# A change to a kernel

A Trainium2 kernel in raw Bass. Each change is traced through the code before it is run; then its result is given, and at the end why.

## The inputs

From the reference program:

~~~python
D_MODEL = 1024
BATCH = 1
SEQ = 512
DEPTH = 1
CHUNK = 64
Q_BLOCK = 128
SB_HEADS = 8
SB_HD = 64
SB_DIM = SB_HEADS * SB_HD
ML_HEADS = 4
ML_HD = 128
ML_DIM = ML_HEADS * ML_HD
CONV_W = 4
MEM_LEN = 256
MEM_HEADS = 4
MEM_HD = 128
MEM_DIM = MEM_HEADS * MEM_HD
N_BRANCH = 3
N_KEYS = 128
N_EXPERTS = N_KEYS * N_KEYS
PEER_HEADS = 8
PEER_QDIM = 256
PEER_HALF = PEER_QDIM // 2
PEER_TOPK = 16
PEER_BLOCK = 128
EPS = 1e-6
IN_COLS = 3 * SB_DIM + 3 * ML_DIM + 2 * ML_HEADS + ML_DIM + MEM_DIM + N_BRANCH * D_MODEL
kernel_name = "hybrid_stickbreak_mlstm_memxattn_peer"
_drawn_inputs = setup_inputs
def setup_inputs(seed: int = 0) -> dict:
    key = jax.random.key(seed)
    ks = jax.random.split(key, 26)
    def nrm(k, shape, scale):
        return jax.random.normal(k, shape, jnp.float32) * scale
    L = DEPTH
    return {
        "x": nrm(ks[0], (BATCH, SEQ, D_MODEL), 1.0),
        "mem": nrm(ks[1], (BATCH, MEM_LEN, D_MODEL), 1.0),
        "g_mix": 1.0 + nrm(ks[2], (L, D_MODEL), 0.1),
        "w_in": nrm(ks[3], (L, D_MODEL, IN_COLS), D_MODEL ** -0.5),
        "b_igate": nrm(ks[4], (L, ML_HEADS), 0.1),
        "b_fgate": 3.0 + nrm(ks[5], (L, ML_HEADS), 0.5),
        "conv_w": nrm(ks[6], (L, CONV_W, 2 * ML_DIM), 0.5),
        "conv_b": nrm(ks[7], (L, 2 * ML_DIM), 0.02),
        "ml_norm_g": 1.0 + nrm(ks[8], (L, ML_HD), 0.1),
        "mem_norm_g": 1.0 + nrm(ks[9], (L, D_MODEL), 0.1),
        "w_mem_kv": nrm(ks[10], (L, D_MODEL, 2 * MEM_DIM), D_MODEL ** -0.5),
        "q_norm_g": 1.0 + nrm(ks[11], (L, MEM_HD), 0.1),
        "k_norm_g": 1.0 + nrm(ks[12], (L, MEM_HD), 0.1),
        "w_sb_o": nrm(ks[13], (L, SB_DIM, D_MODEL), SB_DIM ** -0.5),
        "w_ml_o": nrm(ks[14], (L, ML_DIM, D_MODEL), ML_DIM ** -0.5),
        "w_mem_o": nrm(ks[15], (L, MEM_DIM, D_MODEL), MEM_DIM ** -0.5),
        "b_gate": nrm(ks[16], (L, N_BRANCH * D_MODEL), 0.1),
        "w_out": nrm(ks[17], (L, D_MODEL, D_MODEL), D_MODEL ** -0.5),
        "g_ffn": 1.0 + nrm(ks[18], (L, D_MODEL), 0.1),
        "w_peer_q": nrm(ks[19], (L, D_MODEL, PEER_HEADS * PEER_QDIM), D_MODEL ** -0.5),
        "peer_k1": nrm(ks[20], (L, PEER_HEADS, N_KEYS, PEER_HALF), PEER_HALF ** -0.5),
        "peer_k2": nrm(ks[21], (L, PEER_HEADS, N_KEYS, PEER_HALF), PEER_HALF ** -0.5),
        "peer_u": nrm(ks[22], (L, N_EXPERTS, D_MODEL), D_MODEL ** -0.5),
        "peer_v": nrm(ks[23], (L, N_EXPERTS, D_MODEL), 0.5),
    }
def setup_inputs(seed=0):
    import zlib
    import numpy as np
    out = dict(_drawn_inputs(seed))
    spreads = {}
    factors = {'b_igate': 64.0, 'conv_b': 3.348, 'q_norm_g': 3.16, 'k_norm_g': 3.259}
    for name, (base, spread) in spreads.items():
        noise = np.random.default_rng([zlib.crc32(name.encode()), seed]).standard_normal(out[name].shape)
        drawn = base * np.exp(spread * noise) if base else spread * noise
        out[name] = __import__('jax').numpy.asarray(drawn.astype(out[name].dtype))
    for name, factor in factors.items():
        out[name] = (out[name] * factor).astype(out[name].dtype)
    return out
~~~

## The kernel

This version passes the check below. Parts that the changes do not touch are left out, as marked.

~~~python
from contextlib import ExitStack
import concourse.bass as bass
import numpy as np
from concourse import mybir
F32 = mybir.dt.float32
F32R = mybir.dt.float32r
BF16 = mybir.dt.bfloat16
U32 = mybir.dt.uint32
ALU = mybir.AluOpType
ACT = mybir.ActivationFunctionType
AX = mybir.AxisListType
P = 128
T = 512
TT = T // P
D = 1024
KD = D // P
# ... lines 17 to 21 left out
HD = 128
BANK = 512
# ... lines 24 to 38 left out
RING, N_PRE = 0, NKEYS
# ... lines 40 to 44 left out
SPREAD = 128.0
KEEP = 1.0 - 1.0 / SPREAD
I_T, I_IF, I_N, I_KV, I_G, I_BR, I_OUT, I_PQ = 4, 20, 21, 37, 41, 65, 77, 85
# ... lines 48 to 54 left out
DVE_LOW = (0, 1, I_IF + 1) + tuple(I_KV + d for d in (1, 3, 5, 7)) + (I_PQ - 1,)
# ... lines 56 to 78 left out
C_MIX, C_MEM, C_FFN, C_BGATE, C_CONVW, C_CONVB, C_MLG, C_QG, C_KG, NCOLS = 0, 8, 16, 24, 48, 80, 88, 89, 90, 91
def at_least(eng, sem, value):
    if isinstance(value, int) and value <= 0:
        return
    eng.wait_ge(sem, value)
def build(nc, A, out, gates_dram, pre_dram, acts_dram):
    ctx = ExitStack()
    with ctx:
        def sb(name, cols, dt=F32, rows=P):
            return ctx.enter_context(nc.sbuf_tensor(name, [rows, cols], dt))
        def sem(name):
            return ctx.enter_context(nc.semaphore(name))
        ident = sb("ident", P)
        neg_tri = sb("neg_tri", P)
        neg_ones = sb("neg_ones", P)
        iota_top = sb("iota_top", TOPK)
# ... lines 95 to 100 stand in the diff
        rstd = sb("rstd", 64)
        key_cols = sb("key_cols", 32)
        den = sb("den", 32)
        STORE = 52240
        place = {}
        def carve(name, at, size, dt=F32):
            assert at + size <= STORE, (name, at + size)
            with ExitStack() as held:
                if at:
                    held.enter_context(nc.sbuf_tensor("before_" + name, [P, at], F32))
                place[name] = held.enter_context(nc.sbuf_tensor(name, [P, size], dt))
            return place[name][:, :]
# ... lines 113 to 155 left out
        gate_s = carve("gate_s", 45072, 4096)
        merged_r = carve_r("merged_r", 30720, 8192)
        h_res = carve("h_res", 0, 4096)
# ... lines 159 to 166 stand in the diff
        act_stage = carve("act_stage", 34816, 2048)
        qryT = carve("qryT", 26624, 2048)
        keysT = carve("keysT", 28672, 2048)
# ... lines 170 to 186 left out
        xs3 = xs.rearrange("p (t d) -> p t d", d=D)
        mems3 = mems.rearrange("p (t d) -> p t d", d=D)
# ... lines 189 to 191 left out
        mr4 = parts(memT_r, KD, MEM)
        gr4 = parts(merged_r, KD, T)
        hr4 = parts(hT_r, KD, T)
# ... lines 195 to 200 stand in the diff
        wx4 = w_x.rearrange("p (s w c) -> p s w c", s=2, w=2)
        projT3 = projT.rearrange("p (g t) -> p g t", t=T)
        projR3 = projT_r.rearrange("p (g t) -> p g t", t=T)
# ... lines 204 to 231 left out
        S_X, S_Q, S_K, S_ML, S_H = 0, 6, 22, 30, 46
# ... lines 233 to 250 left out
        vr = vraw.rearrange("p (s c) -> p s c", c=D)
# ... lines 252 to 265 left out
        def bank(b, n=1):
            return ps[:, b * BANK:(b + n) * BANK]
        def block_bank(k):
            return bank(k + 1 if k < KD - 2 else k - 5)
# ... lines 270 to 278 left out
        def slot_of(n):
            if isinstance(n, int) and 2 <= n < 4:
                return wy4[:, n - 2]
            return wx4[:, n - I_PQ] if isinstance(n, int) and I_PQ <= n < I_PQ + 2 else wr4[:, n % 2]
# ... lines 283 to 285 left out
        row_out, row_in, if_in = sem("row_out"), sem("row_in"), sem("if_in")
# ... lines 287 to 300 left out
        h_scaled_act, h_factors = sem("h_scaled_act"), sem("h_factors")
        proj_out, n_out, pq_out, h_out, out_tile = sem("proj_out"), sem("n_out"), sem("pq_out"), sem("h_out"), sem("out_tile")
# ... lines 303 to 305 left out
        y_hi, y_lo, m_hi, m_lo = sem("y_hi"), sem("y_lo"), sem("m_hi"), sem("m_lo")
# ... lines 307 to 320 left out
        qkT_done, qkT_out = sem("qkT_done"), sem("qkT_out")
        ms_ready, mmax_ready, mexp_ready, mp_ready, mpT_done, mpT_out, my_done, my_out = (
            sem("ms_ready"), sem("mmax_ready"), sem("mexp_ready"), sem("mp_ready"), sem("mpT_done"),
# ... lines 324 to 329 stand in the diff
        oh_ready, e2_ready, gate_done, gate_out = sem("oh_ready"), sem("e2_ready"), sem("gate_done"), sem("gate_out")
        block_stored = [sem(f"block_stored{s}") for s in range(2)]
        act_stored = [sem(f"act_stored{s}") for s in range(4)]
# ... lines 333 to 348 left out
        def wait_low_u(eng, n):
            if isinstance(n, int) and n < N_TOP:
                at_least(eng, u_lo, n + 1)
# ... lines 352 to 355 left out
        def _(pool):
# ... lines 357 to 359 left out
            pool.memset(eps_col[:, :], EPS).then_inc(const_set, 1)
# ... lines 361 to 377 left out
            def low_ws(base, count):
                def four(o, m):
                    for q in range(m):
# ... lines 381 to 383 left out
                        pool.tensor_tensor(wr4[:, n % 2, 1, :], raw3[:, n % 4, :], wr4[:, n % 2, 0, :].bitcast(F32),
                                           ALU.subtract).then_inc(w_lo_ready, 1)
# ... lines 386 to 390 left out
            def low_one(n):
                pool.tensor_tensor(slot_of(n)[:, 1, :], raw3[:, n % 4, :], slot_of(n)[:, 0, :].bitcast(F32),
                                   ALU.subtract).then_inc(w_lo_ready, 1)
            for side in range(2):
                for k in range(KD):
                    n = side * KD + k
                    pool.wait_ge(xT_hi, n + 1)
                    pool.tensor_scalar(x_scaled[:, n, :], side_of(xr4[:, 0], k, side).bitcast(F32), SPREAD - 1.0, 1.0,
                                       ALU.mult, ALU.mult).then_inc(x_far, 1)
            for n in range(2, 6):
                pool.wait_ge(w_hi_ready, n)
                at_least(pool, item_done, n - 3)
# ... lines 403 to 406 left out
                low_ws(n, 1)
            low_ws(I_G + GATES_IN_KV, 14)
            for h in range(MLH):
# ... lines 410 to 418 stand in the diff
                pool.tensor_tensor(s_[:, 1, :], raw3[:, n % 4, :], s_[:, 0, :].bitcast(F32),
                                   ALU.subtract).then_inc(w_lo_ready, 1)
            low_ws(I_PQ + 4, ITEMS - I_PQ - 4)
# ... lines 422 to 424 left out
            for n in range(N_TOP):
                pool.wait_ge(u_hi, n + 1)
                pool.tensor_tensor(u2[n % 4][:, 1, :], u_raw[n % 4], u2[n % 4][:, 0, :].bitcast(F32),
                                   ALU.subtract).then_inc(u_lo, 1)
        @block.sync
        def _(sp):
# ... lines 431 to 437 left out
            sp.dma_start(cols[:, :], A["cols"]).then_inc(params_in, 16)
# ... lines 439 to 450 left out
            load_item(4, 0)
            load_item(5, 1)
            sp.wait_ge(rstd_made, 1)
# ... lines 454 to 461 stand in the diff
                for s in range(4):
                    load_item(i * 4 + s, s, 1 - I_T, 3)
            sp.wait_ge(rows_made, 1)
            sp.dma_start(acts_dram[0, 0:4, :], r_max).then_inc(row_out, 16)
            loaded = I_KV - 1
            for m in range(24):
                while loaded <= gate_at(m) + 4:
# ... lines 469 to 475 stand in the diff
                    sp.wait_ge(s_ready, MLH)
                    sp.dma_start(xa3, A["x"].rearrange("(t p) d -> p t d", p=P)).then_inc(xa_in, 16)
                sp.wait_ge(pre_out, m + 1)
# ... lines 479 to 483 left out
            def load_pre(p):
                at_least(sp, br_used if p < 8 else gated, 2 * p - (6 if p < 8 else 14))
                sp.dma_start(gate_s3[:, p % 4, :], pre_dram[p]).then_inc(pre_back[p % 4], 16)
            for p in range(4):
                load_pre(p)
# ... lines 489 to 496 stand in the diff
                        load_item(i * 4 + (I_OUT + s), (I_OUT + s) % 4, 1, made_by_dve)
            load_items(I_OUT, I_PQ, MIX_LOW)
            for n in range(I_PQ, I_PQ + 4):
                load_item(n, n % 4)
            sp.wait_ge(h_out, 2 * TT)
            sp.dma_start(keysT3, A["keysT"]).then_inc(keys_in, 16)
            load_items(I_PQ + 4, ITEMS, len(DVE_LOW))
# ... lines 504 to 507 left out
            def load_v(n, s):
                at_least(sp, v_lo, n - 3)
# ... lines 510 to 514 left out
            def load_g(c, s):
                at_least(sp, w_full, (c - 1) * CH)
                for b in range(0, NBLK, NBLK // 2):
                    part_of_g(c, s, b)
            def load_act(n, s):
                at_least(sp, w_full, n - 3)
                sp.dma_start(ai3[:, s, :], acts_dram[n]).then_inc(act_back[s], 16)
# ... lines 522 to 527 left out
            def spill(n, s):
                sp.wait_ge(gelu_done, n + 1)
                sp.dma_start(acts_dram[n], as3[:, s, :]).then_inc(act_stored[s], 16)
# ... lines 531 to 581 left out
            for t in range(TT - 1):
                sp.wait_ge(flushed, t + 1)
                sp.dma_start(out[t * P:(t + 1) * P, :], h3[:, t, :]).then_inc(stored, 16)
            for h in range(2):
                c_ = slice(h * BANK, (h + 1) * BANK)
                sp.wait_ge(flushed, TT + h)
                sp.dma_start(out[(TT - 1) * P:TT * P, c_], h3[:, TT - 1, c_]).then_inc(stored, 16)
            sp.wait_ge(stored, 16 * (TT + 1))
        @block.tensor
        def _(pe):
# ... lines 592 to 750 left out
            def half(h):
# ... lines 752 to 851 left out
            for h in range(NH):
# ... lines 853 to 866 left out
                at_least(pe, my_out, h)
# ... lines 868 to 871 left out
            def branch(b):
                pe.wait_ge(y_hi, b + 1)
                for i in range(4):
# ... lines 875 to 879 left out
                    for w in range(2):
                        if w:
                            take_item(b * 4 + n, MIX_LOW)
                            if i == 0:
                                pe.wait_ge(y_lo, b + 1)
# ... lines 885 to 896 left out
            for b in range(2):
                pe.wait_ge(m_lo, 2 + 2 * b)
                for j in range(4):
                    n = I_OUT + 4 * b + j
                    if n < I_PQ - 2:
                        n_item(n, n % 2, j, 4 * b, gr4, TT, made=(m_hi, m_lo) if b == 0 else (None, None))
            def out_part(j, t, high_done=None):
                n = I_OUT + 4 + j
                for w in range(2):
                    for k in range(2):
                        ins = pe.matmul(bank(4 + t), gr4[:, w, 2 * j + k, t * P:(t + 1) * P],
                                        wr4[:, n % 2, w, k * BANK:(k + 1) * BANK],
# ... lines 909 to 912 left out
            take_item(I_PQ - 2)
            out_part(2, 0)
            out_part(2, 1)
            take_item(I_PQ - 1)
# ... lines 917 to 921 left out
            out_part(3, 3, hi_used).then_inc(item_done, 1)
            def turn_block(t, k):
                ins = turn(block_bank(k)[:, t * P:(t + 1) * P], hs3[:, t, k * P:(k + 1) * P])
# ... lines 925 to 940 stand in the diff
                pe.wait_ge(pq_out, g + 1)
                at_least(pe, score_out, g - 1)
                for t in range(TT):
# ... lines 944 to 947 left out
            def query_part(n, w, k):
                return pe.matmul(bank(query_bank(n)), wx4[:, n, w, k * P:(k + 1) * P], hr4[:, w, k, :],
                                 start=k + w == 0, stop=k == KD - 1 and w == 1, skip_group_check=True)
            high_ready(I_PQ + 1)
            for k in range(KD):
                if 2 <= k < 4:
                    pe.wait_ge(hT_out, k - 1)
                    for t in range(TT):
                        turn_block(t, KD - 4 + k)
                pe.wait_ge(hT_hi, k + 1)
# ... lines 958 to 961 left out
                if k == 2:
                    take_item(I_PQ)
                if k >= 2:
                    pe.wait_ge(hT_out, k - 1)
                    query_part(0, 1, k - 2)
            pe.wait_ge(hT_out, KD)
            query_part(0, 1, KD - 2)
            query_part(0, 1, KD - 1).then_inc(item_done, 1)
            take_item(I_PQ + 1)
# ... lines 971 to 973 left out
            for n in range(1, 4):
                if n > 1:
                    t_item(I_PQ + n, I_PQ + n, query_bank(n), hr4)
# ... lines 977 to 980 left out
            for n in range(4, 16):
                pe.wait_ge(pq_out, n - 3)
                t_item(I_PQ + n, I_PQ + n, query_bank(n), hr4)
# ... lines 984 to 986 left out
            def turn_lists(t):
                pe.wait_ge(list_ready, t + 1)
                at_least(pe, list_out, t)
# ... lines 990 to 992 left out
            def up(n, s, first=0, last=16):
                for i in range(first, last):
                    k, w = i // 2, i % 2
                    if i == 0:
                        wait_low_u(pe, n)
                        at_least(pe, gelu_done, n - 1)
# ... lines 999 to 1017 left out
            pe.wait_ge(hT_out, KD)
# ... lines 1019 to 1070 left out
        def _(act):
            steps = [0]
            def link(ins):
                steps[0] += 1
                ins.then_inc(act_step, 1)
                act.wait_ge(act_step, steps[0])
# ... lines 1077 to 1079 left out
            for dst, src in ((tri_r, neg_tri[:, :]), (ones_r, neg_ones[:, :]), (ident_bf, ident[:, :]), (mask_bf, mask)):
                act.activation(dst, src, ACT.Copy).then_inc(sb_consts, 1)
# ... lines 1082 to 1087 left out
            def high_w(n, q, back=2):
# ... lines 1089 to 1092 left out
                act.activation(slot_of(n)[:, 0, :], raw3[:, q, :], ACT.Copy, scale=KEEP).then_inc(w_hi_ready, 1)
            def high_x(k, side):
                act.wait_ge(turned, side * KD + k // 2 * 2 + 2)
                act.activation(side_of(xr4[:, 0], k, side), x_part(k, side), ACT.Copy,
                               scale=cols[:, C_MIX + k:C_MIX + k + 1]).then_inc(xT_hi, 1)
# ... lines 1098 to 1101 left out
            act.activation(wr4[:, 1, 0, :], raw3[:, 1, :], ACT.Copy, scale=KEEP).then_inc(w_one_hi, 1)
# ... lines 1103 to 1109 left out
            act.activation(roots[:, 0:TT], sums[:, 0:TT], ACT.Sqrt, bias=eps_col[:, :],
                           scale=1.0 / D).then_inc(rooted, 1)
            high_w(3, 3, back=4)
            def mem_high(k):
                act.wait_ge(turned, 2 * KD + k + 2)
                for i in (k, k + 1):
                    act.activation(mr4[:, 0, i, :], mem_part(i), ACT.Copy,
                                   scale=cols[:, C_MEM + i:C_MEM + i + 1]).then_inc(memT_hi, 1)
                for i in (k, k + 1):
                    act.wait_ge(memT_hi, i + 1)
                    act.activation(mem_scaled[:, i, :], mr4[:, 0, i, :].bitcast(F32), ACT.Copy,
                                   scale=SPREAD - 1.0).then_inc(mem_far, 1)
# ... lines 1122 to 1128 left out
            act.activation(roots[:, TT:S_Q], sums[:, TT:S_Q], ACT.Sqrt, bias=eps_col[:, :],
                           scale=1.0 / D).then_inc(rooted, 1)
# ... lines 1131 to 1160 left out
            act.activation(roots[:, S_Q:S_ML], sums[:, S_Q:S_ML], ACT.Sqrt, bias=eps_col[:, :],
                           scale=1.0 / HD).then_inc(qk_rooted, 1)
# ... lines 1163 to 1174 left out
            def hi_part(h):
                act.wait_ge(keep_ready, h + 1)
                act.activation(lkr[0][h % 2], lk[h % 2], ACT.Copy).then_inc(keep_hi, 1)
# ... lines 1178 to 1184 left out
            def split_high(h):
                act.activation(projR3[:, h, :], projT3[:, 8 + h, :], ACT.Copy, scale=1.0 / SPREAD).then_inc(ml_split_hi, 1)
                act.activation(projR3[:, 4 + h, :], projT3[:, 12 + h, :], ACT.Copy, scale=KEEP).then_inc(ml_split_hi, 1)
            act.wait_ge(silu_done, 8)
            act.preload_act_table_set("natural_log_exp_and_others")
            for p in range(PAIRS):
# ... lines 1191 to 1198 left out
                if p == 0:
                    act.wait_ge(rows_made, 1)
                    act.activation(r_m, r_m, ACT.Exp, scale=-1.0).then_inc(thr_made, 1)
                if p < PAIRS - 1:
                    split_high(p)
            for h in range(MLH):
                act.wait_ge(d_ready, h + 1)
                act.activation(ew[h], ew[h], ACT.Exp, scale=-1.0).then_inc(e_ready, 1)
# ... lines 1207 to 1212 left out
            for h in range(NH):
                act.wait_ge(qkT_done, h + 1)
                act.activation(mem_qT3[:, h, :], bank(h), ACT.Copy, scale=qg_scaled[:, 0:1]).then_inc(qkT_out, 1)
            act.wait_ge(qkT_done, NH + 1)
            act.activation(mem_kT, bank(4, 2), ACT.Copy, scale=cols[:, C_KG:C_KG + 1]).then_inc(qkT_out, 1)
            act.wait_ge(ml_squared, 1)
            act.activation(roots[:, S_ML:S_H], sums[:, S_ML:S_H], ACT.Sqrt, bias=eps_col[:, :],
                           scale=1.0 / HD).then_inc(ml_factors, 1)
            act.wait_ge(y_out, PAIRS)
            act.activation(y_r[:, 0:2048], y_sbT, ACT.Copy, scale=1.0 / SPREAD).then_inc(y_hi, 1)
            high_ws(I_G + 23)
            def mem_exp(h):
                act.wait_ge(mmax_ready, h + 1)
                at_least(act, mpT_done, h - 1)
                for t in range(TT):
                    at = (h % 2) * 2 * BANK + t * MEM
# ... lines 1229 to 1235 left out
            for h in range(NH):
                act.wait_ge(mpT_done, h + 1)
                at_least(act, my_done, h - 1)
                act.activation(probsT[:, h % 2, :, :], bank(4, 2).rearrange("p (m t) -> p m t", t=T),
                               ACT.Copy).then_inc(mpT_out, 1)
                if h + 2 < NH:
                    mem_exp(h + 2)
                elif h == 2:
                    for q in range(MLH):
                        act.wait_ge(mlT_done, q + 1)
                        act.activation(yT[1][:, q, :], bank(q), ACT.Copy,
                                       scale=cols[:, C_MLG:C_MLG + 1]).then_inc(mlT_out, 1)
            high_ws(I_G + 25)
            act.wait_ge(mlT_out, MLH)
            act.activation(y_r[:, 4096:6144], y_mlT, ACT.Copy, scale=1.0 / SPREAD).then_inc(y_hi, 1)
            high_w(I_BR + 2, (I_BR + 2) % 4)
            act.wait_ge(my_out, NH)
            act.wait_ge(y_lo, 1)
            act.activation(y_r[:, 8192:10240], y_memT, ACT.Copy, scale=1.0 / SPREAD).then_inc(y_hi, 1)
            def gate_of(p):
                act.wait_ge(pre_back[p % 4], p // 4 * 16 + 16)
                for e in range(2):
                    pre = gate_s3[:, p % 4, e * T:(e + 1) * T]
                    b_ = C_BGATE + 2 * p + e
                    ins = act.activation(pre, pre, ACT.Sigmoid, bias=cols[:, b_:b_ + 1])
                ins.then_inc(sig_done, 1)
            def merged_hi(q):
                act.wait_ge(br_used, 18 + 2 * q)
                act.activation(merged_r[:, q * D:(q + 1) * D], bank(2 * q, 2), ACT.Copy,
                               scale=1.0 / SPREAD).then_inc(m_hi, 1)
# ... lines 1266 to 1275 left out
            merged_hi(3)
            def square_h(b, t):
                c_ = S_H + 4 * (1 - b) + t
# ... lines 1279 to 1284 stand in the diff
                link(square_h(0, t))
            high_ws(I_PQ - 1)
            link(square_h(0, 2))
# ... lines 1288 to 1315 stand in the diff
                act.wait_ge(score_done, g + 1)
                at_least(act, score_used, g + 1 - SCORE_SLOTS)
                act.activation(sc3[:, g % SCORE_SLOTS, :], bank(4 + s % 2), ACT.Copy).then_inc(score_out, 1)
            def high_u(n, s):
                act.wait_ge(u_in[s], (n - s) * 4 + 16 if isinstance(n, int) else n * 4 + (16 - 4 * s))
                at_least(act, u_done, n - 3)
                act.activation(u2[s][:, 0, :], u_raw[s], ACT.Copy, scale=KEEP).then_inc(u_hi, 1)
            def query(n):
                act.wait_ge(item_done, I_PQ + n + 1)
                at_least(act, score_done, n - 3)
                act.activation(qryT3[:, n % 4, :], bank(query_bank(n)), ACT.Copy).then_inc(pq_out, 1)
                if 2 <= n < 14:
                    high_w(I_PQ + n + 2, (I_PQ + n + 2) % 4)
# ... lines 1329 to 1352 left out
            def gate_copy(g, i):
                act.wait_ge(gate_done, g + 1)
                act.activation(stage4[:, i // 4 % 2, :, (i % 4) * GT:(i % 4 + 1) * GT],
                               bank(2 + 2 * (i % 4 % 3), 2).rearrange("p (q k) -> p k q", k=NKEYS),
                               ACT.Copy).then_inc(gate_out, 1)
            def gate_blocks(j):
                for b in range(4):
                    at_least(act, block_stored[b % 2], j * 32 + (b // 2) * 16)
# ... lines 1361 to 1375 left out
            def prepare(n, s):
                act.wait_ge(v_in[s], (n - s) * 4 + 16 if isinstance(n, int) else n * 4 + (16 - 4 * s))
                at_least(act, down_done, n - 3)
                act.activation(v2[s][:, 0, :], vr[:, s, :], ACT.Copy, scale=KEEP).then_inc(v_hi, 1)
                act.wait_ge(w_full, n + 1)
                act.activation(w2[:, s, 0, :], wf[:, s % 2, :], ACT.Copy, scale=1.0 / SPREAD).then_inc(w_hi, 1)
# ... lines 1382 to 1395 left out
        def _(dve):
            steps = [0]
            def link(ins):
                steps[0] += 1
                ins.then_inc(dve_step, 1)
                dve.wait_ge(dve_step, steps[0])
            dve.wait_ge(const_made, 4)
            dve.tensor_tensor(rest_r, neg_ones[:, :], neg_tri[:, :], ALU.subtract).then_inc(sb_consts, 1)
            def low_w(n):
                dve.wait_ge(w_hi_ready, max(n, 1))
                at_least(dve, item_done, n - 1)
                dve.tensor_tensor(wr4[:, n % 2, 1, :], raw3[:, n % 4, :], wr4[:, n % 2, 0, :].bitcast(F32),
# ... lines 1408 to 1413 stand in the diff
                                     op0=ALU.mult, op1=ALU.mult, accum_out=sums[:, 0:1]).then_inc(squared, 1)
            dve.wait_ge(w_in[0], 16)
            dve.tensor_scalar(wr4[:, 0, 0, :], raw3[:, 0, :], KEEP, None, ALU.mult).then_inc(w_hi_ready, 1)
            low_w(0)
            def x_low(k, side):
# ... lines 1419 to 1421 left out
                dve.scalar_tensor_tensor(out=side_of(xr4[:, 1], k, side), in0=x_part(k, side), scalar=key_cols[:, k:k + 1],
                                         in1=x_scaled[:, n, :], op0=ALU.mult, op1=ALU.subtract).then_inc(xT_out, 1)
            def mem_low(k):
                dve.wait_ge(mem_far, k + 1)
                dve.scalar_tensor_tensor(out=mr4[:, 1, k, :], in0=mem_part(k), scalar=key_cols[:, KD + k:KD + k + 1],
                                         in1=mem_scaled[:, k, :], op0=ALU.mult, op1=ALU.subtract).then_inc(memT_out, 1)
# ... lines 1428 to 1430 left out
            dve.tensor_tensor(wr4[:, 1, 1, :], raw3[:, 1, :], wr4[:, 1, 0, :].bitcast(F32), ALU.subtract).then_inc(w_lo_dve, 1)
# ... lines 1432 to 1434 left out
            dve.reciprocal(rstd[:, 0:TT], roots[:, 0:TT]).then_inc(rstd_made, 1)
            for k in range(4):
                mem_low(k)
            def take_keys():
                dve.wait_ge(rooted, 2)
                link(dve.reciprocal(rstd[:, TT:S_Q], roots[:, TT:S_Q]))
                dve.wait_ge(item_done, K_AT[3] + 1)
                for t in range(MT):
                    dve.tensor_scalar(mem_k3[:, t, :], bank(6 + t), rstd[:, TT + t:TT + t + 1], None,
                                      ALU.mult).then_inc(k_out, 1)
            def square_keys():
                dve.wait_ge(k_out, MT)
                link(dve.tensor_tensor(qk_squares[:, 2048:3072], mem_k, mem_k, ALU.mult))
                dve.tensor_reduce(sums[:, S_K:S_ML], qk_squares[:, 2048:3072].rearrange("p (g c) -> p g c", c=HD), AX.X,
                                  ALU.add).then_inc(qk_squared, 1)
            dve.wait_ge(row_in, 16)
            link(dve.tensor_copy(rstd_b.rearrange("q (t p) -> q t p", p=P), rstd_p.rearrange("q (p t) -> q t p", p=P)))
            def conv(g):
                dve.wait_ge(proj_out, g + 1)
                at_least(dve, silu_done, g - 1)
                x_, y_ = projT3[:, 8 + g, :], conv_out[:, g % 2, :]
                w = [cols[:, C_CONVW + g * 4 + k:C_CONVW + g * 4 + k + 1] for k in range(4)]
                link(dve.tensor_scalar(y_, x_, w[3], cols[:, C_CONVB + g:C_CONVB + g + 1], ALU.mult, ALU.add))
                for k in range(3):
                    lag = 3 - k
                    ins = dve.scalar_tensor_tensor(out=y_[:, lag:T], in0=x_[:, 0:T - lag], scalar=w[k],
                                                   in1=y_[:, lag:T], op0=ALU.mult, op1=ALU.add)
# ... lines 1462 to 1493 left out
            dve.tensor_tensor(r_m, r_b, r_max, ALU.add).then_inc(rows_made, 1)
# ... lines 1495 to 1515 left out
            for m in range(3):
                take_gate(m)
                low_w(I_KV + 3 + 2 * m)
                if m == 0:
                    dve.wait_ge(n_out, 4 * TT)
                    link(dve.tensor_tensor(qk_squares[:, 0:2048], mem_q, mem_q, ALU.mult))
                    dve.tensor_reduce(sums[:, S_Q:S_K], qk_squares[:, 0:2048].rearrange("p (g c) -> p g c", c=HD), AX.X,
                                      ALU.add).then_inc(qk_squared, 1)
# ... lines 1524 to 1530 left out
            def norm_q():
# ... lines 1532 to 1534 left out
                dve.tensor_tensor(q_, q_, spread(rstd[:, S_Q:S_K], 16, HD), ALU.mult).then_inc(qk_normed, 1)
            def norm_k():
                k_ = mem_k.rearrange("p (g c) -> p g c", c=HD)
                dve.tensor_tensor(k_, k_, spread(rstd[:, S_K:S_ML], 8, HD), ALU.mult).then_inc(qk_normed, 1)
# ... lines 1539 to 1555 left out
            def low_part(h):
                dve.wait_ge(keep_hi, h + 1)
                dve.tensor_tensor(lkr[1][h % 2], lk[h % 2], lkr[0][h % 2].bitcast(F32), ALU.subtract).then_inc(keep_lo, 1)
            def take_y(p):
                dve.wait_ge(y_done, p + 1)
                dve.tensor_scalar(yT[0][:, p, :], bank(6), SPREAD, None, ALU.mult).then_inc(y_out, 1)
            def decay(h):
                if h == 0:
                    dve.wait_ge(row_in, 32)
# ... lines 1565 to 1571 left out
            def split_low(h):
                dve.wait_ge(ml_split_hi, 2 * h + 1)
                dve.scalar_tensor_tensor(out=projR3[:, 8 + h, :], in0=projR3[:, h, :].bitcast(F32), scalar=1.0 - SPREAD,
                                         in1=projT3[:, 8 + h, :], op0=ALU.mult, op1=ALU.add).then_inc(ml_split_lo, 1)
                dve.wait_ge(ml_split_hi, 2 * h + 2)
                dve.tensor_tensor(projR3[:, 12 + h, :], projT3[:, 12 + h, :], projR3[:, 4 + h, :].bitcast(F32),
                                  ALU.subtract).then_inc(ml_split_lo, 1)
# ... lines 1579 to 1641 left out
            dve.tensor_reduce(sums[:, S_ML:S_H], squares.rearrange("p (g c) -> p g c", c=HD), AX.X,
                              ALU.add).then_inc(ml_squared, 1)
# ... lines 1644 to 1666 left out
            def low_y(b):
                dve.wait_ge(y_hi, b + 1)
                dve.scalar_tensor_tensor(out=y_r[:, b * 4096 + 2048:(b + 1) * 4096],
                                         in0=y_r[:, b * 4096:b * 4096 + 2048].bitcast(F32), scalar=1.0 - SPREAD,
                                         in1=(y_sbT, y_mlT, y_memT)[b], op0=ALU.mult, op1=ALU.add).then_inc(y_lo, 1)
# ... lines 1672 to 1677 left out
            for h in range(NH):
# ... lines 1679 to 1685 left out
                dve.tensor_scalar(yT[2][:, h, :], bank(6), SPREAD, None, ALU.mult).then_inc(my_out, 1)
                if h + 2 < NH:
                    mem_share(h + 2)
            def gate_branch(b, i):
                dve.wait_ge(item_done, b * 4 + (I_BR + i + 1))
                dve.wait_ge(sig_done, b * 4 + (i + 1))
                for e in range(2):
                    g = 2 * i + e
                    dve.scalar_tensor_tensor(out=mergedT3[:, g, :] if b == 0 else bank(g), in0=bank(g), scalar=SPREAD,
# ... lines 1695 to 1698 left out
                for e in range(2):
# ... lines 1700 to 1702 left out
                    dve.tensor_tensor(m_ if b == 1 else bank(g), bank(g), m_, ALU.add).then_inc(br_used, 1)
            def merged_lo(q):
                dve.wait_ge(m_hi, q + 1)
                dve.scalar_tensor_tensor(out=merged_r[:, 4096 + q * D:4096 + (q + 1) * D],
                                         in0=merged_r[:, q * D:(q + 1) * D].bitcast(F32), scalar=1.0 - SPREAD,
                                         in1=bank(2 * q, 2), op0=ALU.mult, op1=ALU.add).then_inc(m_lo, 1)
            low_y(1)
            dve.wait_ge(y_lo, 2)
# ... lines 1711 to 1714 left out
                gate_branch(1, i)
            for i in (0, 2):
                gate_branch(2, i)
# ... lines 1718 to 1751 stand in the diff
            def add_last(t):
                if t < TT - 1:
                    dve.wait_ge(out_tile, t + 1)
# ... lines 1755 to 1777 stand in the diff
                    return x[:, g * width:(g + 1) * width]
                for g in range(n):
                    ins = dve.max(vals[g][:, 0:8], at(src, g))
# ... lines 1781 to 1796 left out
            def candidates(t):
# ... lines 1798 to 1800 left out
                link(dve.tensor_tensor(cand[:, t % 2 * 2048:(t % 2 + 1) * 2048].rearrange(
                    "p (h i j) -> p h i j", i=TOPK, j=TOPK),
                                       v_[:, :, 0, :].unsqueeze(3).broadcast_to([P, PH, TOPK, TOPK]),
                                       v_[:, :, 1, :].unsqueeze(2).broadcast_to([P, PH, TOPK, TOPK]), ALU.add))
# ... lines 1805 to 1810 left out
            def winners(t):
                L = lists[t % 2]
                b_ = best_v.rearrange("p (h r) -> p h r", r=TOPK)
                dve.tensor_tensor(L.gate.rearrange("p (h r) -> p h r", r=TOPK), b_,
                                  b_[:, :, 0:1].broadcast_to([P, PH, TOPK]), ALU.subtract).then_inc(cand_top, 1)
# ... lines 1816 to 1823 left out
            def finish_lists(t):
# ... lines 1825 to 1830 left out
                for n in range(2):
                    dve.tensor_reduce(L.out[:, n, :], pick[n].rearrange("p (q i) -> p q i", i=TOPK), AX.X, ALU.add)
# ... lines 1833 to 1838 left out
            def take_lists(t):
                c_ = slice(t * P, (t + 1) * P)
# ... lines 1841 to 1843 left out
                dve.tensor_tensor(e_bf[:, 3, c_], bank(2)[:, 2 * P:3 * P], e_bf[:, 2, c_],
                                  ALU.subtract).then_inc(list_out, 1)
# ... lines 1846 to 1873 left out
            def low_u(n, s):
                dve.wait_ge(u_hi, n + 1)
                dve.tensor_tensor(u2[s][:, 1, :], u_raw[s], u2[s][:, 0, :].bitcast(F32),
                                  ALU.subtract).then_inc(u_lo_dve, 1)
# ... lines 1878 to 1895 left out
            def prepare_four(c, par, first=0, last=CH):
                for s in range(first, last):
# ... lines 1898 to 1906 left out
                    dve.tensor_tensor(v2[s][:, 1, :], vr[:, s, :], v2[s][:, 0, :].bitcast(F32),
                                      ALU.subtract).then_inc(v_lo, 1)
                    dve.wait_ge(w_hi, n + 1)
                    dve.scalar_tensor_tensor(out=w2[:, s, 1, :], in0=w2[:, s, 0, :].bitcast(F32),
                                             scalar=-KEEP * SPREAD, in1=wf[:, s % 2, :], op0=ALU.mult,
                                             op1=ALU.add).then_inc(w_lo, 1)
# ... lines 1913 to 1923 left out
            for q in range(TT - 1):
                dve.wait_ge(tile_done, q + 1)
                dve.scalar_tensor_tensor(out=h3[:, q, :], in0=bank(2 * q, 2), scalar=SPREAD, in1=h3[:, q, :],
                                         op0=ALU.mult, op1=ALU.add).then_inc(flushed, 1)
            for h in range(2):
                c_ = slice(h * BANK, (h + 1) * BANK)
                dve.wait_ge(tile_done, TT + h)
                dve.scalar_tensor_tensor(out=h3[:, TT - 1, c_], in0=bank(2 * TT - 2 + h), scalar=SPREAD,
                                         in1=h3[:, TT - 1, c_], op0=ALU.mult, op1=ALU.add).then_inc(flushed, 1)
def layouts(I):
    def f(n):
        return np.asarray(I[n])
    def cols(v):
# ... lines 1937 to 1968 left out
def kernel(**inputs):
# ... lines 1970 to 1978 left out
    acts_dram = nc.dram_tensor("acts_out", (N_PRE - RING, P, T), F32, kind="Internal").ap()
# ... lines 1980 to 1982 left out
~~~

## The check

Each version is built for the chip and then run in the instruction-level simulator with its race detector on. The run must end, and the outputs must be finite and agree with the reference within bounds. A version can fail by a data race, a semaphore race, a deadlock, NaN or inf, wrong values, a read of memory that it has not written, or a refusal by the build. The simulator fills memory that was never written with NaN and refuses most reads of bytes that still belong to an earlier tile.

## Change 1, to the kernel above

~~~diff
--- before.py
+++ after.py
@@ -95,6 +95,7 @@
         eps_col = sb("eps_col", 1)
         cols = sb("cols", NCOLS)
         qg_scaled = sb("qg_scaled", 1)
+        g_small = sb("g_small", KD)
         bif = sb("bif", 2, rows=4)
         sums = sb("sums", 64)
         roots = sb("roots", 64)
@@ -159,8 +160,7 @@
         hT_r = carve_r("hT_r", 4096, 8192)
         h_scaled = carve("h_scaled", 22528, 4096)
         junk = carve("junk", 43008, 1024)
-        g_row = carve("g_row", 44032, 1024)
-        g_line = carve("g_line", 45072, 1024)
+        h_far = carve("h_far", 44032, 2048)
         w_x = carve_r("w_x", 46096, 4096)
         u_raw = [carve(f"uraw{s}", at, 1024) for s, at in enumerate((12288, 13312, 22528, 23552))]
         u_pairs = [carve_r(f"u_r{s}", at, 2048) for s, at in enumerate((24576, 36864, 18432, 20480))]
@@ -195,6 +195,7 @@
         h3 = h_res.rearrange("p (t d) -> p t d", d=D)
         hs3 = h_scaled.rearrange("p (t d) -> p t d", d=D)
         xa3 = x_again.rearrange("p (t d) -> p t d", d=D)
+        hf3 = h_far.rearrange("p (k t) -> p k t", t=T)
         raw3 = w_raw.rearrange("p (s c) -> p s c", c=D)
         wr4 = w_r.rearrange("p (s w c) -> p s w c", s=2, w=2)
         wy4 = w_y.rearrange("p (s w c) -> p s w c", s=2, w=2)
@@ -324,6 +325,7 @@
             sem("mpT_out"), sem("my_done"), sem("my_out"))
         h_rooted, h_normed, hT_done, hT_hi, hT_out = (
             sem("h_rooted"), sem("h_normed"), sem("hT_done"), sem("hT_hi"), sem("hT_out"))
+        h_far_made = sem("h_far_made")
         score_done, score_out, score_used = sem("score_done"), sem("score_out"), sem("score_used")
         cand_top, cand_exp, list_ready, list_turned, list_out = (
             sem("cand_top"), sem("cand_exp"), sem("list_ready"), sem("list_turned"), sem("list_out"))
@@ -410,9 +412,14 @@
                 pool.wait_ge(e_ready, h + 1)
                 keep_causal(ew[h], e_masked)
             low_ws(I_G + 18, I_PQ - 1 - I_G - 18)
-            pool.wait_ge(h_normed, TT)
             for n in range(I_PQ, I_PQ + 4):
                 pool.wait_ge(w_hi_ready, n)
+                if n == I_PQ + 2:
+                    for k in range(KD):
+                        pool.wait_ge(hT_hi, k + 1)
+                        at_least(pool, hT_out, k - 3)
+                        pool.tensor_scalar(hf3[:, k % 4, :], hr4[:, 0, k, :].bitcast(F32), SPREAD - 1.0, 1.0,
+                                           ALU.mult, ALU.mult).then_inc(h_far_made, 1)
                 if n >= I_PQ + 2:
                     pool.wait_ge(item_done, n - 3)
                 s_ = slot_of(n)
@@ -454,8 +461,6 @@
             sp.dma_start(acts_dram[1, 0, :].rearrange("(p t) -> p t", p=P), rstd[:, 0:TT]).then_inc(row_out, 16)
             sp.wait_ge(row_out, 16)
             sp.dma_start(rstd_p, acts_dram[1, 0, :].partition_broadcast(P)).then_inc(row_in, 16)
-            sp.dma_start(acts_dram[2, 0:2, :].rearrange("a b -> (a b)").rearrange("(p k) -> p k", k=KD),
-                         cols[:, C_FFN:C_FFN + KD]).then_inc(row_out, 16)
             for n in range(6, I_IF + 8):
                 load_item(n, n % 4)
             with sp.Fori((I_IF + 8) // 4, (I_KV - 1) // 4) as i:
@@ -469,7 +474,7 @@
                     load_item(loaded, loaded % 4)
                     loaded += 1
                 if m == 1:
-                    sp.wait_ge(row_out, 48)
+                    sp.wait_ge(row_out, 32)
                     sp.dma_start(r_all, acts_dram[0, 0:4, :].rearrange("h t -> (h t)").partition_broadcast(P)
                                  ).then_inc(row_in, 16)
                 if m == 20:
@@ -489,8 +494,6 @@
             for p in range(4, 12):
                 load_item(I_BR + p, (I_BR + p) % 4)
                 load_pre(p)
-            sp.wait_ge(y_lo, 3)
-            sp.dma_start(g_row, acts_dram[2, 0:2, :].rearrange("a b -> (a b)").partition_broadcast(P)).then_inc(row_in, 16)
             def load_items(first, last, made_by_dve):
                 with sp.Fori((first - I_OUT) // 4, (last - I_OUT) // 4) as i:
                     for s in range(4):
@@ -925,16 +928,15 @@
                 if t == TT - 1:
                     ins.then_inc(hT_done, 1)
             def turn_h(t, half):
-                pe.wait_ge(h_normed if t % 2 else h_scaled_act, t // 2 * 2 + half + 1)
+                if t == TT - 1 and half == 1:
+                    pe.wait_ge(h_scaled_act, 1)
+                else:
+                    pe.wait_ge(h_normed, 2 * t + half + 1)
                 for k in range(4 * half, min(4 * half + 4, KD - 2)):
                     if t == 0 and k >= 3:
                         pe.wait_ge(h_out, TT + k - 2)
                     turn_block(t, k)
-            turn_h(0, 0)
-            turn_h(1, 0)
-            turn_h(0, 1)
-            turn_h(1, 1)
-            for t in range(2, TT):
+            for t in range(TT):
                 turn_h(t, 0)
                 turn_h(t, 1)
             def key_scores(g, s):
@@ -1279,6 +1281,7 @@
                 act.wait_ge(h_out, b * TT + t + 1)
                 return act.activation(junk[:, 0:BANK], h3[:, t, b * BANK:(b + 1) * BANK], ACT.Square,
                                       accum_out=sums[:, c_:c_ + 1])
+            link(act.activation(roots[:, 60:61], eps_col[:, :], ACT.Sqrt))
             for n in range(I_OUT + 3, I_OUT + 7):
                 high_w(n, n % 4)
             for t in range(2):
@@ -1288,28 +1291,20 @@
             square_h(0, 3).then_inc(h_rooted, 1)
             for n in range(I_PQ, I_PQ + 2):
                 high_w(n, n % 4, back=n + 4 - I_PQ)
-            link(act.activation(roots[:, 60:61], eps_col[:, :], ACT.Sqrt))
             act.wait_ge(h_factors, 1)
             def root_h(t):
                 c_ = slice(S_H + t, S_H + t + 1)
                 link(square_h(1, t))
                 act.activation(roots[:, c_], sums[:, c_], ACT.Sqrt, bias=sums[:, S_H + 8 + t:S_H + 9 + t],
                                scale=1.0 / (D * SPREAD * SPREAD)).then_inc(h_rooted, 1)
-            def scale_h(t):
-                act.wait_ge(h_factors, t + 2)
-                for b in range(2):
-                    half = slice(b * BANK, (b + 1) * BANK)
-                    act.activation(hs3[:, t, half], hs3[:, t, half], ACT.Copy,
-                                   scale=rstd[:, S_H + t:S_H + t + 1]).then_inc(h_scaled_act, 1)
-            root_h(0)
-            root_h(1)
-            scale_h(0)
-            root_h(2)
-            root_h(3)
-            scale_h(2)
+            for t in range(TT):
+                root_h(t)
+            act.wait_ge(h_factors, TT + 1)
+            act.activation(hs3[:, TT - 1, BANK:D], h3[:, TT - 1, BANK:D], ACT.Copy,
+                           scale=rstd[:, S_H + TT - 1:S_H + TT]).then_inc(h_scaled_act, 1)
             for k in range(KD):
                 act.wait_ge(hT_done, k + 1)
-                act.activation(hr4[:, 0, k, :], block_bank(k), ACT.Copy, scale=1.0 / SPREAD).then_inc(hT_hi, 1)
+                act.activation(hr4[:, 0, k, :], block_bank(k), ACT.Copy, scale=g_small[:, k:k + 1]).then_inc(hT_hi, 1)
             for n in range(I_PQ + 2, I_PQ + 4):
                 high_w(n, n % 4, back=4)
             def score_copy(g, s):
@@ -1408,6 +1403,7 @@
                                   ALU.subtract).then_inc(w_lo_dve, 1)
             dve.wait_ge(params_in, 16)
             dve.tensor_scalar(qg_scaled[:, :], cols[:, C_QG:C_QG + 1], HD_SCALE, None, ALU.mult)
+            dve.tensor_scalar(g_small[:, :], cols[:, C_FFN:C_FFN + KD], 1.0 / SPREAD, None, ALU.mult)
             link(dve.tensor_scalar(key_cols[:, 0:2 * KD], cols[:, C_MIX:C_MIX + 2 * KD], SPREAD, None, ALU.mult))
             dve.wait_ge(x_in[0], 16)
             dve.scalar_tensor_tensor(out=sb_v[:, 0:D], in0=xs3[:, 0, :], scalar=1.0, in1=xs3[:, 0, :],
@@ -1718,34 +1714,23 @@
                 gate_branch(2, i + 1)
                 merged_lo(i)
                 merged_lo(i + 1)
-            dve.wait_ge(row_in, 48)
-            dve.tensor_copy(g_line.rearrange("q (k p) -> q k p", p=P), g_row.rearrange("q (p k) -> q k p", k=KD))
             dve.wait_ge(xa_in, 16)
             def add_x(b, t):
                 c_ = slice(b * BANK, (b + 1) * BANK)
                 dve.tensor_tensor(h3[:, t, c_], bank(4 * b + t), xa3[:, t, c_], ALU.add).then_inc(h_out, 1)
-            def times_g(b, t):
-                c_ = slice(b * BANK, (b + 1) * BANK)
-                dve.wait_ge(h_out, b * TT + t + 1)
-                dve.tensor_tensor(hs3[:, t, c_], h3[:, t, c_], g_line[:, c_], ALU.mult)
             def factor_h(t):
                 c_ = slice(S_H + t, S_H + t + 1)
                 dve.wait_ge(h_rooted, t + 2)
                 dve.reciprocal(rstd[:, c_], roots[:, c_]).then_inc(h_factors, 1)
-            def norm_h(t):
+            def norm_h(t, b):
+                half = slice(b * BANK, (b + 1) * BANK)
                 dve.wait_ge(h_factors, t + 2)
-                for b in range(2):
-                    half = slice(b * BANK, (b + 1) * BANK)
-                    dve.tensor_scalar(hs3[:, t, half], hs3[:, t, half], rstd[:, S_H + t:S_H + t + 1], None,
-                                      ALU.mult).then_inc(h_normed, 1)
+                dve.tensor_scalar(hs3[:, t, half], h3[:, t, half], rstd[:, S_H + t:S_H + t + 1], None,
+                                  ALU.mult).then_inc(h_normed, 1)
             dve.wait_ge(item_done, I_OUT + 4)
             for t in range(TT):
                 add_x(0, t)
-            for t in range(2):
-                times_g(0, t)
             low_w(I_PQ - 1)
-            for t in range(2, TT):
-                times_g(0, t)
             dve.wait_ge(h_rooted, 1)
             dve.tensor_scalar(sums[:, S_H + 8:S_H + 12], sums[:, S_H + 4:S_H + 8], 1.0 / (D * SPREAD * SPREAD),
                               EPS / (SPREAD * SPREAD), ALU.mult, ALU.add).then_inc(h_factors, 1)
@@ -1755,23 +1740,25 @@
                 else:
                     dve.wait_ge(item_done, I_OUT + 8)
                 add_x(1, t)
-            for t in range(2):
-                add_last(t)
-                times_g(1, t)
+            add_last(0)
+            add_last(1)
             factor_h(0)
+            norm_h(0, 0)
+            norm_h(0, 1)
+            add_last(2)
             factor_h(1)
-            add_last(2)
-            norm_h(1)
+            norm_h(1, 0)
             add_last(3)
-            times_g(1, 2)
+            norm_h(1, 1)
             factor_h(2)
-            times_g(1, 3)
+            norm_h(2, 0)
             factor_h(3)
-            norm_h(3)
+            norm_h(2, 1)
+            norm_h(3, 0)
             for k in range(KD):
-                dve.wait_ge(hT_hi, k + 1)
-                dve.scalar_tensor_tensor(out=hr4[:, 1, k, :], in0=hr4[:, 0, k, :].bitcast(F32), scalar=1.0 - SPREAD,
-                                         in1=block_bank(k), op0=ALU.mult, op1=ALU.add).then_inc(hT_out, 1)
+                dve.wait_ge(h_far_made, k + 1)
+                dve.scalar_tensor_tensor(out=hr4[:, 1, k, :], in0=block_bank(k), scalar=cols[:, C_FFN + k:C_FFN + k + 1],
+                                         in1=hf3[:, k % 4, :], op0=ALU.mult, op1=ALU.subtract).then_inc(hT_out, 1)
             def top16(vals, idx, width, src, src2):
                 n = len(vals)
                 def at(x, g):
~~~

### Trace

**Step 1. The hunks, in order.**
- Allocation: adds `g_small`, 8 columns of SBUF.
- Carves: `g_row` (44032) and `g_line` (45072) go. `h_far` takes 44032..46080, viewed as `hf3` with four slots of 512.
- Semaphores: adds `h_far_made`.
- Pool: drops `wait_ge(h_normed, TT)`. Adds eight `tensor_scalar` writes of `hf3` inside the low-part loop, at `n == I_PQ + 2`.
- Sync: drops the store to `acts_dram[2]` and the `g_row` load. The `row_out` wait goes from 48 to 32.
- PE: `turn_h` waits on `h_normed` at `2 * t + half + 1`, except the last half, which waits on `h_scaled_act`. The order is now t = 0..3.
- ACT: the `roots[:, 60:61]` link moves earlier. `scale_h` is replaced by one half-tile. `hr4[:, 0]` is scaled by `g_small`.
- DVE: makes `g_small`. Drops `g_line` and `times_g`. `norm_h(t, b)` reads `h3`. The low part of hT reads `hf3` after `h_far_made`.

**Step 2. `g_small`.** DVE writes it after `params_in`. The next instruction is a `link`, on which DVE waits. ACT reads `g_small` at the hT_hi loop, after `hT_done`, which PE reaches only after DVE's much later `h_normed`. Does the link's wait cover `g_small`'s own completion? The Trainium skill's VectorE page says one intervening DVE op removes the stale read, and many intervene here; its PSUM page calls the VectorE queue strict FIFO. The same shape is used by `qg_scaled` just above. This place looks harmless.

**Step 3. `row_out` and `row_in`.** Increments of `row_out` were: rstd store 16, the removed store 16, `r_max` store 16. Two remain, giving 32, and `wait_ge(row_out, 32)` demands both. `row_in` loses its third load and its `wait_ge(row_in, 48)` together. The earlier waits of 16 and 32 keep their loads. The counts balance.

**Step 4. `h_normed` counts.** DVE issues `norm_h` as (0,0), (0,1), (1,0), (1,1), (2,0), (2,1), (3,0): seven increments. PE asks for 1, 2, 3, 4, 5, 6, 7, and for the eighth half `h_scaled_act` 1. ACT's half waits `h_factors` TT + 1 = 5, which is one increment for the bias and four for `factor_h`. `factor_h(3)` waits `h_rooted` 5, met after `root_h(3)`. All values are reachable. The last half also needs `h3[:, 3, BANK:D]`, which ACT already read in `square_h(1, 3)` after `h_out` 8. This part closes.

**Step 5. Space of `h_far`.** It spans 44032..46080 and overlaps `gate_s` (45072..49168). Pool's first write follows `hT_hi` 1, which follows PE's turns, which follow `h_normed`, which DVE issues after its last `gate_branch`. It stays clear of `junk` (ends at 44032) and `w_x` (starts at 46096). Whoever uses the range later is in lines left out.

**Step 6. Numerics of the new split.** With B = h/SPREAD in the bank, high = B·g/128, far = high·127, low = B·g − 127·high. Then low is about B·g/128 plus 128 times the rounding residue. That is the form the old line had, `(1 - SPREAD) * high + bank`, with g folded in. Both new operands of DVE are legal: one PSUM tensor, one SBUF tensor, a `[P, 1]` scalar. Pool reads and writes SBUF only, so it never touches PSUM.

**Step 7. The Pool loop by hand.** I_PQ is 85.
- n = 85: waits `w_hi_ready` 85, writes the low half of `wx4[:, 0]`.
- n = 86: waits `w_hi_ready` 86, writes the low half of `wx4[:, 1]`.
- n = 87: first `pool.wait_ge(w_hi_ready, n)`, that is 87. Only after that wait comes `if n == I_PQ + 2`, with the eight `hf3` writes and their `h_far_made` increments.

Question: can `w_hi_ready` reach 87 before the `hf3` work is done? Item 0 is counted by DVE, item 1 goes to `w_one_hi`, and items 2 onward are counted by ACT's `high_w`. So item n brings the count to n. `low_w` waits `max(n, 1)` in agreement. The 87th increment is that of `high_w(87)`.

**Step 8. Where ACT issues `high_w(87)`.** The printed order is: items I_OUT + 3 .. I_OUT + 6, then `high_ws(I_PQ - 1)`, then `for n in range(I_PQ, I_PQ + 2)` (85 and 86), then `root_h`, the half-tile scaling, and the loop
`for k in range(KD): act.wait_ge(hT_done, k + 1)`.
Only after it stands `for n in range(I_PQ + 2, I_PQ + 4): high_w(n, n % 4, back=4)`. So 87 needs `hT_done` 8.

**Step 9. What `hT_done` 7 needs.** `turn_h` runs k to `min(4 * half + 4, KD - 2)`, so it turns blocks 0..5 and `hT_done` stops at 6. Blocks 6 and 7 are turned in PE's query loop:
`if 2 <= k < 4: pe.wait_ge(hT_out, k - 1)` then `turn_block(t, KD - 4 + k)`.
At k = 2 PE waits `hT_out` 1 before turning block 6, because `block_bank(6)` is `bank(1)`, which block 0 holds.

**Step 10. What `hT_out` 1 needs.** DVE's loop at k = 0 now has `dve.wait_ge(h_far_made, k + 1)`, that is 1. Before the change it waited on `hT_hi` 1, which ACT supplies directly. `h_far_made` is incremented only by Pool, behind the wait of step 7.

The ring is therefore:
- Pool at `w_hi_ready` 87, for ACT's `high_w(87)`.
- ACT at k = 6 of its loop, at `hT_done` 7, for PE's block 6.
- PE at `hT_out` 1, for DVE's k = 0.
- DVE at `h_far_made` 1, for Pool.

**Step 11. Can something loosen the ring?** Could unseen increments put `w_hi_ready` at 87 early? The wait of n guards Pool's read of item n's high half, and no other printed wait there orders Pool after it (`item_done` n − 3 concerns item 83). An earlier count would leave the passing version with an unordered read. Could PE skip the wait? `at_least` is not used there; it is a plain `wait_ge`. Each engine's waits hold its own stream, so Pool cannot run the `hf3` writes ahead of the wait. The ring holds on every schedule.

**Step 12. The remaining slots of `hf3`.** `at_least(pool, hT_out, k - 3)` at k = 4 asks for 1, meaning slot 0 was consumed. This is right, though execution does not get there. `item_done` n − 3 = 84 and 85 for the `wr4` slots also fits items 83 and 84.

**Step 13. Weighing.** The constants, counts of `h_normed` and `row_out`, carves and arithmetic all close. The placement of the `hf3` work behind the wait for item 87 gives a four-engine cycle that no timing avoids. The unseen later user of 44032..46080 would matter only after that point. The forecast is a run that stops with Pool, ACT, PE and DVE waiting on each other.

Verdict before the run: it deadlocks (chance of passing: 3 in 100).

### Result

The version deadlocked.

~~~text
DeadlockException: Deadlock detected!
simulate(): machine quiescent with 31 timeline(s) still parked — deadlock:
  core 0 I-11352: parked on SemWait { wait: SyncWait { sync_type: semaphore, id: 131, ant_name: Some("w_lo_ready"), wait_mode: sem_ge_reg, wait_value: None, wait_reg: Some("SP_tmp_820") }, receive_overhead_ns: 0 }
  core 0 I-285: parked on SemWait { wait: SyncWait { sync_type: semaphore, id: 130, ant_name: Some("w_hi_ready"), wait_mode: sem_ge_imm, wait_value: Some(87), wait_reg: None }, receive_overhead_ns: 8 }
  core 0 I-3902: parked on SemWait { wait: SyncWait { sync_type: semaphore, id: 208, ant_name: Some("hT_out"), wait_mode: sem_ge_imm, wait_value: Some(1), wait_reg: None }, receive_overhead_ns: 29 }
  core 0 I-7807: parked on SemWait { wait: SyncWait { sync_type: semaphore, id: 206, ant_name: Some("hT_done"), wait_mode: sem_ge_imm, wait_value: Some(7), wait_reg: None }, receive_overhead_ns: 8 }
[cut]
~~~

## Trying a fix

Step 10 gives the ring. Pool is parked at `w_hi_ready` 87, PE at `hT_out` 1 and ACT at `hT_done` 7; DVE's `h_far_made` wait lies beyond the cut. The `hf3` work must precede Pool's wait for item 87, which it does not need.

~~~diff
--- before.py
+++ after.py
@@ -414,5 +414,4 @@
             low_ws(I_G + 18, I_PQ - 1 - I_G - 18)
             for n in range(I_PQ, I_PQ + 4):
-                pool.wait_ge(w_hi_ready, n)
                 if n == I_PQ + 2:
                     for k in range(KD):
@@ -421,4 +420,5 @@
                         pool.tensor_scalar(hf3[:, k % 4, :], hr4[:, 0, k, :].bitcast(F32), SPREAD - 1.0, 1.0,
                                            ALU.mult, ALU.mult).then_inc(h_far_made, 1)
+                pool.wait_ge(w_hi_ready, n)
                 if n >= I_PQ + 2:
                     pool.wait_ge(item_done, n - 3)
~~~

Pool now makes all eight `hf3` blocks after item 86 and before waiting for 87. `h_far_made` 1 and 2 let DVE give `hT_out` 1 and 2, PE turns blocks 6 and 7, and ACT reaches `high_w(87)`. Each low-part write keeps its `w_hi_ready` wait, and no count or space changes. The remaining risk is a hidden race over 44032..46080 or over `w_x`, now that `wait_ge(h_normed, TT)` is gone; passing is likely. Chance of passing: 80 in 100.

The patched version passed the check.

The pass confirms that the wait ring is open and that the counts, the `h_far` space and the outputs hold in the simulator; the patched version was not run on a chip. The patch cures the fault by order alone and gives up no part of the change. The item 87 wait still stands before the read that needs it. The printed lines show no second place to mend.

## Why change 1 failed

The deciding rule comes from the code: each stream stops at its own wait, and no other increment supplies the awaited counts. Before the change these lines were safe because DVE's low part waited on `hT_hi`, straight from ACT, and needed nothing from Pool. A chip would hang too (not run); the Trainium skill's page on debugging hangs lists an unsatisfiable set of semaphore waits as a cause.

The trace in hindsight. The first forecast, a deadlock, was right. Step 10 decided it, built on the counts of steps 7 to 9.

Step 6 is false in "With B = h/SPREAD in the bank": `root_h` uses `scale=1.0 / (D * SPREAD * SPREAD)`, so `rstd` is SPREAD over the rms and the bank holds SPREAD times the normalised h. The conclusion that the split has the old form stands.

Step 2 cites the rule that one intervening DVE op removes a stale read, which is about a reader on the same engine, though the reader of `g_small` is ACT. What supports the place is the long wait chain from later DVE instructions, together with the strict FIFO order of the VectorE queue.

Step 5 left the later users of 44032..46080 to unprinted lines. The patched version keeps that carve and passes, so this doubt is settled for the check.

To carry over. When new work is put on an engine that now feeds another engine's loop, list every wait above it in that stream and follow each awaited count to its producer, checking that the producer does not need the new work first.
